# A change to a kernel

A Trainium2 kernel in raw Bass. Each change is traced through the code before it is run; then its result is given, and at the end why.

## The inputs

From the reference program:

~~~python
D_MODEL = 2048
BATCH = 1
SEQ = 256
DEPTH = 2
DEC_BATCH = 8
DEC_SEQ = 8
PAST_LEN = 2048
PAGE_SIZE = 128
N_MIXERS = 2
N_CONV_LAYERS = (DEPTH + 1) // 2
N_MLSTM_LAYERS = DEPTH // 2
CONV_WIDTH = 31
CONV_STATE = CONV_WIDTH - 1
N_HEADS = 8
DV_HEAD = D_MODEL // N_HEADS
DQK_HEAD = DV_HEAD // 2
CHUNK = 64
D_FF = -(-8 * D_MODEL // (3 * 256)) * 256
RMS_EPS = 1e-6
LN_EPS = 1e-5
kernel_name = 'hybrid_conformer_conv_mlstm_decoder_step'
_drawn_inputs = setup_inputs
def setup_inputs(seed: int = 0) -> dict:
    key = jax.random.key(seed)
    ks = iter(jax.random.split(key, 40))
    def nrm(shape, scale):
        return scale * jax.random.normal(next(ks), shape, jnp.float32)
    D = D_MODEL
    NC, NM = N_CONV_LAYERS, N_MLSTM_LAYERS
    HK = N_HEADS * DQK_HEAD
    HV = N_HEADS * DV_HEAD
    return {
        'x_prompt': nrm((BATCH, SEQ, D), 1.0),
        'x_sample': nrm((DEC_BATCH, DEC_SEQ, D), 1.0),
        'cache_conv': nrm((NC, DEC_BATCH, CONV_STATE, D), 0.5),
        'state_C': nrm((NM, DEC_BATCH, N_HEADS, DQK_HEAD, DV_HEAD), 0.3),
        'state_n': nrm((NM, DEC_BATCH, N_HEADS, DQK_HEAD), 0.3),
        'state_m': nrm((NM, DEC_BATCH, N_HEADS), 0.5),
        'conv_w_pw1': nrm((NC, D, 2 * D), D ** -0.5),
        'conv_b_pw1': nrm((NC, 2 * D), 0.02),
        'conv_w_dw': nrm((NC, CONV_WIDTH, D), CONV_WIDTH ** -0.5),
        'conv_b_dw': nrm((NC, D), 0.02),
        'conv_ln_g': 1.0 + nrm((NC, D), 0.05),
        'conv_ln_b': nrm((NC, D), 0.02),
        'conv_w_pw2': nrm((NC, D, D), D ** -0.5),
        'conv_b_pw2': nrm((NC, D), 0.02),
        'mlstm_w_q': nrm((NM, D, HK), D ** -0.5),
        'mlstm_w_k': nrm((NM, D, HK), D ** -0.5),
        'mlstm_w_v': nrm((NM, D, HV), D ** -0.5),
        'mlstm_w_o': nrm((NM, D, HV), D ** -0.5),
        'mlstm_w_i': nrm((NM, D, N_HEADS), D ** -0.5),
        'mlstm_b_i': -3.0 + nrm((NM, N_HEADS), 0.1),
        'mlstm_w_f': nrm((NM, D, N_HEADS), D ** -0.5),
        'mlstm_b_f': 3.0 + nrm((NM, N_HEADS), 0.1),
        'mlstm_g_norm': 1.0 + nrm((NM, HV), 0.05),
        'mlstm_w_out': nrm((NM, HV, D), HV ** -0.5),
        'ffn_w_gate': nrm((DEPTH, D, D_FF), D ** -0.5),
        'ffn_w_up': nrm((DEPTH, D, D_FF), D ** -0.5),
        'ffn_w_down': nrm((DEPTH, D_FF, D), D_FF ** -0.5),
        'norm_mix_pre': 1.0 + nrm((DEPTH, D), 0.05),
        'norm_mix_post': 1.0 + nrm((DEPTH, D), 0.05),
        'norm_ffn_pre': 1.0 + nrm((DEPTH, D), 0.05),
        'norm_ffn_post': 1.0 + nrm((DEPTH, D), 0.05),
    }
def setup_inputs(seed=0):
    import zlib
    import numpy as np
    out = dict(_drawn_inputs(seed))
    spreads = {}
    factors = {}
    for name, (base, spread) in spreads.items():
        noise = np.random.default_rng([zlib.crc32(name.encode()), seed]).standard_normal(out[name].shape)
        drawn = base * np.exp(spread * noise) if base else spread * noise
        out[name] = __import__('jax').numpy.asarray(drawn.astype(out[name].dtype))
    for name, factor in factors.items():
        out[name] = (out[name] * factor).astype(out[name].dtype)
    return out
~~~

## The kernel

This version passes the check below. Parts that the changes do not touch are left out, as marked.

~~~python
from contextlib import ExitStack
import concourse.bass as bass
from concourse import mybir
ALU = mybir.AluOpType
ACT = mybir.ActivationFunctionType
F32 = mybir.dt.float32
F32R = mybir.dt.float32r
P = 128
BIG = -1.0e30
AHEAD = 3
SLOTS = 4
BANKS = 4
class Phase:
    def __init__(self, name, units, groups, dmas):
        self.name, self.units, self.groups, self.dmas = name, units, groups, dmas
def plan(C, FC, H):
# ... lines 17 to 19 left out
    order = [Phase("pw1", C // 2, C // 2, 2), Phase("pw2", C // 2, C // 4, 2), *ups(0),
             Phase("qkv", C // 2, H, 3), Phase("o", C // 2, C // 4, 3), Phase("out", C // 2, C // 4, 2), *ups(1)]
    unit = group = landed = 0
    for p in order:
        p.unit0, p.group0, p.landed0 = unit, group, landed
# ... lines 25 to 41 left out
):
    _, TP, D = x_prompt.shape
    B, L, _ = x_sample.shape
    TS = B * L
    T = TP + TS
    C = D // P
    _, _, H, DK, DV = state_C.shape
    W = conv_w_dw.shape[1]
    TAIL = W - 1
    DFF = ffn_w_gate.shape[2]
    FC = DFF // P
    assert DK == P and DV == 2 * P and TP == 2 * P and TS <= 64 and C == 2 * H
# ... lines 54 to 59 stand in the diff
    up_first = {"up0a": 0, "up0b": segs[0] // 2, "up1a": FC // 2, "up1b": FC // 2 + segs[0] // 2}
    seg_of = {"a": 0, "b": segs[0]}
    sq_no = {"pw2": 0, "down0b": 1, "out": 2, "down1b": 3}
    sq_preps = ["pw1", "up0a", "qkv", "up1a"]
# ... lines 64 to 67 left out
    with ctx:
        def sem(name):
            return ctx.enter_context(nc.semaphore(name))
        at = [(nc.sbuf_base + 63) // 64 * 64]
        def sb(name, shape, dt=F32, place=None):
            size = 4
            for n in shape[1:]:
                size *= n
            where = at[0] if place is None else place[0]
            nxt = (where + size + 31) // 32 * 32
            if place is None:
                at[0] = nxt
            else:
                place[0] = nxt
            return nc.alloc_sbuf_tensor_at(name, list(shape), dt, offset=where)
# ... lines 83 to 88 stand in the diff
        hi = sb("hi", [P, SLOTS, 2, 512], F32R)
        lo = sb("lo", [P, SLOTS, 2, 512], F32R)
        shared_at = at[0]
        hh = sb("hh", [P, segs[0], T], F32R)
        hl = sb("hl", [P, segs[0], T], F32R)
        shared_end = at[0]
        vrows = sb("vrows", [P, 2, P])
        n_wdw = W * C
        vcol = sb("vcol", [P, 2 * P + n_wdw])
        ident = sb("ident", [P, P])
# ... lines 99 to 123 left out
        u_prm = sb("u_prm", [P, C, TAIL + TP], place=here)
# ... lines 125 to 127 left out
        wdw_rows = sb("wdw_rows", [P, 4, P], place=here)
# ... lines 129 to 163 left out
        PS = ctx.enter_context(nc.psum_tensor("PS", [P, 8, 512], F32))
        v_at = {}
        vec_dmas = []
# ... lines 167 to 172 left out
        for name, ap, n in (("b_pw1", conv_b_pw1, 2 * C), ("b_dw", conv_b_dw, C), ("ln_g", conv_ln_g, C),
                            ("ln_b", conv_ln_b, C), ("b_pw2", conv_b_pw2, C), ("g_mh", mlstm_g_norm, C)):
            v_at[name] = P + r0
            vec_dmas.append((r0, n, 1, ap.rearrange("l (c p) -> (l c) p", p=P)))
# ... lines 177 to 179 left out
        def vec(name, c, n=1):
            return vcol[:, bass.ds(c + v_at[name], n)]
        raw_in = [sem(f"raw_in{s}") for s in range(SLOTS)]
# ... lines 183 to 189 stand in the diff
        prep_sq, prep_hi, prep_lo, prep_sum = sem("prep_sq"), sem("prep_hi"), sem("prep_lo"), sem("prep_sum")
        stat_sum, stat_root, stat_inv, ln_step = sem("stat_sum"), sem("stat_root"), sem("stat_inv"), sem("ln_step")
        sums_clear = sem("sums_clear")
        br_out, br_sq, br_acc = sem("br_out"), sem("br_sq"), sem("br_acc")
        up_gate, up_silu, up_prod, up_hi, h_ready = (sem(n) for n in ("up_gate", "up_silu", "up_prod", "up_hi", "h_ready"))
        glu_in, glu_sig, glu_out, conv_step, conv_sq, conv_sum = (
            sem(n) for n in ("glu_in", "glu_sig", "glu_out", "conv_step", "conv_sq", "conv_sum"))
        u_packed, u_turned, u_copied, u_out = sem("u_packed"), sem("u_turned"), sem("u_copied"), sem("u_out")
        gate_mm, row_dve, row_act, row_turned, row_cols, n0_turned = (
            sem(n) for n in ("gate_mm", "row_dve", "row_act", "row_turned", "row_cols", "n0_turned"))
        masks_ready, w_if_ready = sem("masks_ready"), sem("w_if_ready")
        head_rows, tables, scores, kv_turned = sem("head_rows"), sem("tables"), sem("scores"), sem("kv_turned")
        decay_in, decay_exp, qw_ready, qn_ready = sem("decay_in"), sem("decay_exp"), sem("qw_ready"), sem("qn_ready")
        kw_ready, kw_seq_ready, v_ready, prob_ready = sem("kw_ready"), sem("kw_seq_ready"), sem("v_ready"), sem("prob_ready")
        den_done, den_abs, den_max, den_inv, num_done = (sem(n) for n in ("den_done", "den_abs", "den_max", "den_inv", "num_done"))
        hq_ready, hq_sq, hq_sum, hq_ln, hq_rs, hn_ready = (
            sem(n) for n in ("hq_ready", "hq_sq", "hq_sum", "hq_ln", "hq_rs", "hn_ready"))
        Cp_done, Cp_read, Cs_done, C_new, n_scaled, n_done = (
            sem(n) for n in ("Cp_done", "Cp_read", "Cs_done", "C_new", "n_scaled", "n_done"))
        o_exp, o_plus, o_gate = sem("o_exp"), sem("o_plus"), sem("o_gate")
        C_out, Cp_out, m_out, n_turned, n_copied, y_turned, y_copied, stored = (
            sem(n) for n in ("C_out", "Cp_out", "m_out", "n_turned", "n_copied", "y_turned", "y_copied", "stored"))
        def landed(phase, k, s):
            return phase.landed0 + 16 * phase.dmas * (k + 1)
        def bank_of(group):
            return (group % 2) * BANKS
        def wait_bank(eng, p, g, m):
            if m < BANKS - 1:
                eng.wait_ge(bank_done, g * 3 + (3 * p.group0 + m + 1))
            else:
                eng.wait_ge(units_used, g * p.units + (p.unit0 + p.units))
# ... lines 221 to 224 left out
        def weight_dmas(p, g, j, slot):
# ... lines 226 to 240 left out
            else:
                w, first = {"pw2": (conv_w_pw2[0], 0), "o": (mlstm_w_o[0], 0), "out": (mlstm_w_out[0], 0)}.get(
# ... lines 243 to 247 left out
                else:
                    yield raw[:, slot, 1, 0:256], w[:, 1, 0:256]
                    yield raw[:, slot, 1, 256:512], w[:, 1, 256:512]
        block = ctx.enter_context(nc.Block())
        @block.sync
        def _(sp):
            for t in range(2):
                sp.dma_start(x_rows[:, t, :], x_prompt[0, t * P:(t + 1) * P, :]).then_inc(x_in, 16)
# ... lines 256 to 271 stand in the diff
                        for j in range(p.units):
                            load(p, it * per + r, j, r * p.units + j, it * (per * p.units) + (p.unit0 + r * p.units + j))
# ... lines 274 to 285 stand in the diff
                            pattern=[[-1, P]], channel_multiplier=1).then_inc(consts_ready, 1)
            g.memset(ones[:, :], 1.0).then_inc(consts_ready, 1)
            g.memset(eps[:, 0:1], RMS_EPS).then_inc(consts_ready, 1)
            g.memset(eps[:, 1:2], LN_EPS).then_inc(consts_ready, 1)
            pool.dma_start(cache_rows[:, :, :], cache_conv[0].rearrange("(r b) t d -> (b t) r d", r=2)).then_inc(cache_in, 16)
            pool.dma_start(conv_sample[0, :, 0:TAIL - L, :], cache_conv[0, :, L:TAIL, :]).then_inc(stored, 16)
            def clear_sums(k, *sums):
                for s in sums:
                    last = g.memset(s[:, :], 0.0)
                last.then_inc(sums_clear, 1)
# ... lines 296 to 312 left out
            with nc.allow_non_contiguous_dma(reason="gate weights and states of a few bytes a row"):
                pool.dma_start(w_if[:, :, 0:H], mlstm_w_i[0].rearrange("(c p) h -> p c h", p=P)).then_inc(gates_in, 16)
                pool.dma_start(w_if[:, :, 32:32 + H], mlstm_w_f[0].rearrange("(c p) h -> p c h", p=P)).then_inc(gates_in, 16)
                pool.dma_start(b_gate[:, 0:1], mlstm_b_i.rearrange("l h -> h l")).then_inc(gates_in, 16)
# ... lines 317 to 332 left out
            last = g.affine_select(out=seg[:, :], in_=seg[:, :], compare_op=ALU.is_ge, fill=0.0, base=L - 1,
                                   pattern=[[L, B]], channel_multiplier=-1)
            last.then_inc(masks_ready, 1)
# ... lines 336 to 344 left out
            for b in range(B):
                pool.dma_start(conv_sample[0, b, TAIL - L:TAIL, :], u_rows[b * L:(b + 1) * L, 0, :]).then_inc(u_out, 16)
            pool.dma_start(conv_prompt[0, 0, :, :], u_rows[0:TAIL, 1, :]).then_inc(u_out, 16)
# ... lines 348 to 350 left out
            pool.dma_start(C0[:, :, :], state_C[0, :, 0, :, :].rearrange("b k v -> k b v")).then_inc(C0_in, 16)
# ... lines 352 to 361 left out
                pool.dma_start(m_sample[0].rearrange("b h -> h b"), m_row[:, TP + L - 1:T:L]).then_inc(m_out, 16)
            def states(h, last):
                pool.wait_ge(C_new, h * B + B)
# ... lines 365 to 370 stand in the diff
            with pool.Fori(0, H - 1) as h:
                states(h, False)
            states(H - 1, True)
            sum_prep("up1a", 4)
            pool.wait_ge(n_copied, 1)
            pool.dma_start(n_sample[0].rearrange("b h k -> (b h) k"), vrows[0:B * H, 0, :]).then_inc(stored, 16)
            pool.dma_start(n_prompt[0].rearrange("b h k -> (b h) k"), vrows[B * H:B * H + H, 0, :]).then_inc(stored, 16)
            pool.wait_ge(Cp_out, 16 * H)
            pool.wait_ge(C_out, 16 * H)
            pool.wait_ge(m_out, 32)
            for k in range(C // 4):
                cols = slice(512 * k, 512 * (k + 1))
                pool.wait_ge(y_copied, 3 * (k + 1))
                for t in range(2):
                    pool.dma_start(y_prompt[0, t * P:(t + 1) * P, cols], y_rows[:, t, cols]).then_inc(stored, 16)
                pool.dma_start(y_sample.rearrange("b t d -> (b t) d")[:, cols], y_rows[0:TS, 2, cols]).then_inc(stored, 16)
            pool.wait_ge(u_out, 16 * (B + 1))
            pool.wait_ge(stored, 16 * (3 + 3 * (C // 4)))
        def window(p, w, split, before):
            fixed = isinstance(w, int)
            for j in range(p.units):
# ... lines 392 to 397 stand in the diff
                    if u >= p.units * p.groups:
                        if p.name not in follows:
                            continue
                        q, r = follows[p.name], u - p.units * p.groups
                    split(q, r // SLOTS, (q.unit0 + r) % SLOTS, q.unit0 + r)
                else:
                    split(p, w * (p.units // SLOTS) + k // SLOTS, k % SLOTS, w * p.units + (p.unit0 + k))
            for f in before.get(p.units, []):
                f()
        @block.scalar
        def _(act):
# ... lines 409 to 415 stand in the diff
                act.wait_ge(stat_sum, k)
                for src, dst in pieces:
                    last = s.activation(dst, src, ACT.Sqrt, bias=eps[:, 0:1], scale=1.0 / D)
                    last.then_inc(stat_root, 1)
            def squares(p, local, group):
                b = bank_of(group)
                for m in range(BANKS):
                    chunk = local * BANKS + m
                    written = br_out if m < BANKS - 1 else banks_read
                    if p.name in ("pw2", "out"):
                        wait_bank(act, p, local, m)
                        if p.name == "pw2":
                            ins = s.activation(branch[:, chunk, :], PS[:, b + m, 0:T], ACT.Identity, bias=vec("b_pw2", chunk))
                        else:
                            ins = s.activation(branch[:, chunk, :], PS[:, b + m, 0:T], ACT.Copy)
                        ins.then_inc(written, 1)
# ... lines 432 to 434 left out
            def plain_out(p, local, group):
                wait_bank(act, p, local, BANKS - 1)
                b = bank_of(group)
                s.activation(branch[:, bass.ds(local * BANKS, BANKS), :], PS[:, bass.ds(b, BANKS), 0:T],
                             ACT.Copy).then_inc(banks_read, 1)
# ... lines 440 to 442 left out
            def up_second_half(e, chunk):
                act.wait_ge(up_prod, e + 1)
                s.activation(hh[:, bass.ds(chunk, 2), :], tB[:, :, :], ACT.Copy).then_inc(up_hi, 1)
            def glu(local):
                act.wait_ge(glu_in, local + 1)
                for i in range(2):
                    s.activation(tB[:, i, :], tB[:, i, :], ACT.Sigmoid,
                                 bias=vec("b_pw1", local * 2 + (C + i))).then_inc(glu_sig, 1)
# ... lines 451 to 457 stand in the diff
                q = C // 2 * prep_no[name] + j
                if name in ("pw1", "up0a", "qkv", "up1a"):
                    layer_norm = {"pw1": "mix_pre0", "up0a": "ffn_pre0", "qkv": "mix_pre1", "up1a": "ffn_pre1"}[name]
                    act.wait_ge(prep_front, q + 1)
                    k = C // 2 * sq_preps.index(name) + j
                    if k >= 2:
# ... lines 464 to 470 stand in the diff
                    for c in (2 * j, 2 * j + 1):
                        last = s.activation(branch[:, c, :], branch[:, c, :], ACT.Silu, bias=vec("ln_b", c),
                                            scale=vec("ln_g", c))
                    last.then_inc(prep_act, 1)
                    act.wait_ge(prep_act, j + 1)
                    s.activation(xh[:, 2 * j:2 * j + 2, :], branch[:, 2 * j:2 * j + 2, :], ACT.Copy).then_inc(prep_hi, 1)
                elif name == "out":
                    act.wait_ge(prep_front, q + 1)
                    s.activation(xh[:, 2 * j:2 * j + 2, :], hn[:, 2 * j:2 * j + 2, :], ACT.Copy).then_inc(prep_hi, 1)
# ... lines 480 to 482 left out
                return out
            def stat_rx(k, group):
# ... lines 485 to 494 stand in the diff
                    last = s.activation(u_smp[:, 2 * j + i, :, 0:TAIL], PS[:, 4 + j % 4, i * B * TAIL:(i + 1) * B * TAIL].rearrange(
                        "p (b t) -> p b t", b=B), ACT.Copy)
                last.then_inc(cache_ready, 1)
            before = preps("pw1", [lambda: stat_rx(1, 0)])
            for j in range(C // 2):
                before[j].append(lambda j=j: cache_turn(j))
            window(first, 0, split, before)
            p = first
# ... lines 503 to 507 left out
            def u_copies():
                act.wait_ge(banks_read, p.group0)
                for b in range(B):
                    last = s.activation(u_new[:, :, b * L:(b + 1) * L], u_smp[:, :, b, TAIL:TAIL + L], ACT.Copy)
                last.then_inc(u_packed, 1)
                for half in range(2):
                    for k in range(C // 4):
# ... lines 515 to 517 left out
                        s.activation(u_rows[0:n, half, 512 * k:512 * (k + 1)], PS[0:n, bank, :], ACT.Copy).then_inc(u_copied, 1)
# ... lines 519 to 521 left out
            before = preps("pw2")
# ... lines 523 to 549 left out
            def row_gates():
                act.wait_ge(row_dve, 4)
                s.activation(f_abs[:, :], f_abs[:, :], ACT.Exp, scale=-1.0).then_inc(row_act, 1)
# ... lines 553 to 559 left out
            def cell_top(h):
# ... lines 561 to 564 left out
                s.activation(v_tok[:, 0:2, :], PS[:, 5, :].rearrange("p (t v) -> p t v", t=2), ACT.Copy).then_inc(v_ready, 1)
# ... lines 566 to 570 left out
            def cell_norm(h):
                act.wait_ge(hq_sum, h + 1)
                s.activation(root[:, :], PS[:, 6, 0:T], ACT.Ln, bias=eps[:, 0:1], scale=1.0 / DV).then_inc(hq_ln, 1)
# ... lines 574 to 581 stand in the diff
            before = preps("qkv", [lambda: stat_rx(6, p.group0), row_gates])
            bank = BANKS * ((p.group0 - 1) % 2)
            before[0] = [lambda: squares(ph["down0b"], ph["down0b"].groups - 1, p.group0 - 1),
                         lambda: stat(5, (PS[:, bank, 0:T], root[:, :]))] + before[0]
            window(p, 0, split, before)
            with act.Fori(1, p.groups) as w:
                window(p, w, split, cell_before(w - 1))
            p = ph["o"]
            window(p, 0, split, cell_before(H - 1))
            def o_exps(local):
                act.wait_ge(banks_read, ph["o"].group0 + local + 1)
                s.activation(branch[:, bass.ds(local * BANKS, BANKS), :], branch[:, bass.ds(local * BANKS, BANKS), :],
                             ACT.Exp, scale=-1.0).then_inc(o_exp, 1)
# ... lines 595 to 603 left out
            act.wait_ge(Cp_out, 16 * H)
# ... lines 605 to 608 left out
            for k in range(C // 4):
                for t in range(3):
                    n = P if t < 2 else TS
                    act.wait_ge(y_turned, 3 * k + t + 1)
                    s.activation(y_rows[0:n, t, 512 * k:512 * (k + 1)], PS[0:n, (3 * k + t) % 8, :], ACT.Copy).then_inc(y_copied, 1)
        @block.vector
        def _(dve):
# ... lines 616 to 625 stand in the diff
                return t[:, :].rearrange("p (a t) -> p a t", a=1).broadcast_to([P, n, T])
            def add_squares(p, local):
                for m in range(BANKS):
# ... lines 629 to 657 left out
            def up_part3(e, chunk):
                dve.wait_ge(up_hi, e + 1)
                v.tensor_tensor(hl[:, bass.ds(chunk, 2), :], tB[:, :, :], hh[:, bass.ds(chunk, 2), :].bitcast(F32),
# ... lines 661 to 667 stand in the diff
                v.tensor_tensor(tB[:, :, :], PS[:, bass.ds(b + 2, 2), 0:T], wide(rx), ALU.mult).then_inc(glu_in, 1)
            def glu_out_part(local):
                for i in range(2):
                    c = local * 2 + i
                    dve.wait_ge(glu_sig, local * 2 + (i + 1))
                    v.scalar_tensor_tensor(out=u_prm[:, c, TAIL:TAIL + TP], in0=tA[:, i, 0:TP], scalar=vec("b_pw1", c),
                                           in1=tB[:, i, 0:TP], op0=ALU.add, op1=ALU.mult)
                    last = v.scalar_tensor_tensor(
# ... lines 676 to 678 left out
                last.then_inc(banks_read, 1)
            def conv_taps(local, group, taps):
                if taps[0] == 0:
                    dve.wait_ge(banks_read, group + 1)
                for j in taps:
                    for i in range(2):
# ... lines 685 to 691 stand in the diff
                                out = branch[:, c, TP:T].rearrange("p (b t) -> p b t", b=B)
                                u = u_smp[:, c, :, j:j + L]
                            if j == 0:
                                v.tensor_scalar(out, u, w_j, vec("b_dw", c), ALU.mult, ALU.add).then_inc(conv_step, 1)
                            else:
                                dve.wait_ge(conv_step, k - 3)
                                v.scalar_tensor_tensor(out=out, in0=u, scalar=w_j, in1=out, op0=ALU.mult,
                                                       op1=ALU.add).then_inc(conv_step, 1)
# ... lines 700 to 705 left out
            def prep_front_part(name, j):
                q = C // 2 * prep_no[name] + j
                two = slice(2 * j, 2 * j + 2)
                if name == "pw1":
                    for c in (2 * j, 2 * j + 1):
                        dve.wait_ge(x_turned, c + 1)
                        last = v.tensor_copy(x[:, c, :], PS[:, 4 + c % 4, 0:T])
                    last.then_inc(prep_front, 1)
                elif name in ("up0a", "qkv", "up1a", "end"):
# ... lines 715 to 718 left out
                    for c in (2 * j, 2 * j + 1):
                        last = v.scalar_tensor_tensor(out=x[:, c, :], in0=branch[:, c, :], scalar=vec(post, c),
                                                      in1=x[:, c, :], op0=ALU.mult, op1=ALU.add)
                    last.then_inc(prep_front, 1)
# ... lines 723 to 728 left out
            def prep_back_part(name, j):
                k = C // 2 * prep_no[name] + j
                dve.wait_ge(prep_hi, k + 1)
                two = slice(2 * j, 2 * j + 2)
                if name in ("pw2", "out"):
                    src = branch if name == "pw2" else hn
                    v.tensor_tensor(xl[:, two, :], src[:, two, :], xh[:, two, :].bitcast(F32), ALU.subtract).then_inc(prep_lo, 1)
                else:
                    pre = {"pw1": "mix_pre0", "up0a": "ffn_pre0", "qkv": "mix_pre1", "up1a": "ffn_pre1"}[name]
                    for c in (2 * j, 2 * j + 1):
                        last = v.scalar_tensor_tensor(out=xl[:, c, :], in0=x[:, c, :], scalar=vec(pre, c),
                                                      in1=xh[:, c, :].bitcast(F32), op0=ALU.mult, op1=ALU.subtract)
# ... lines 741 to 774 stand in the diff
                g = first.groups - 1
                glu_in_part(g, g)
                glu_out_part(g)
                conv_taps(g, g, range(W))
# ... lines 779 to 787 left out
                inverse(2, rp)
            window(p, 0, split, preps("pw2", first=[last_conv, ln_stats], then=[lambda: clear_acc()]))
            def squares_window(p, w):
# ... lines 791 to 800 stand in the diff
                a, da, b, db = (ph[f"{n}{l}{s_}"] for s_ in "ab" for n in ("up", "down"))
                window(a, 0, split, preps(f"up{l}a", first=[lambda: add_squares(prev, prev.groups - 1),
                                                           lambda: inverse(k_inv, rp)],
                                          then=[lambda: inverse(k_inv + 1, rx)]))
                for up, down in ((a, da), (b, db)):
# ... lines 806 to 813 left out
                    last = up_window(up.groups)
# ... lines 815 to 822 left out
            def steps():
                k = [0]
                def link(ins):
                    k[0] += 1
                    ins.then_inc(row_dve, 1)
# ... lines 828 to 853 left out
                cols = lambda r, k: PS[0:r, 5, k:k + 3 * H].rearrange("p (t h) -> p t h", t=3)
# ... lines 855 to 910 left out
            def cell_norm(h):
                dve.wait_ge(hq_rs, h + 1)
                for i in range(2):
                    last = v.scalar_tensor_tensor(out=hn[:, h * 2 + i, :], in0=hq[:, i, :],
                                                  scalar=vec("g_mh", h * 2 + i), in1=root[:, :], op0=ALU.mult, op1=ALU.mult)
                last.then_inc(hn_ready, 1)
# ... lines 917 to 919 left out
                dve.wait_ge(Cp_read, h + 1)
                v.tensor_tensor(n_head(n_new), tC[:, 0, 0:B], Cn_prm[:, DV:DV + B], ALU.add)
                v.tensor_copy(n_new[:, bass.ds(h + B * H, 1)], Cn_prm[:, DV + B:DV + B + 1]).then_inc(n_done, 1)
            def cell_state(h, pair):
                dve.wait_ge(Cs_done, h * (B // 2) + (pair + 1))
                for i in range(2):
                    b = 2 * pair + i
                    v.scalar_tensor_tensor(out=C0[:, b, :], in0=C0[:, b, :], scalar=g_state[:, b:b + 1],
                                           in1=PS[:, 5 + 2 * (pair % 2), i * DV:(i + 1) * DV], op0=ALU.mult, op1=ALU.add).then_inc(C_new, 1)
# ... lines 929 to 932 left out
            before = preps("qkv", first=[lambda: add_branch(ph["down0b"], ph["down0b"].groups - 1, p.group0 - 1),
                                         lambda: inverse(5, rp)], then=[lambda: inverse(6, rx), steps])
# ... lines 935 to 944 stand in the diff
                wait_bank(dve, ph["o"], local, 3)
                v.tensor_tensor(branch[:, four, :], PS[:, 0:BANKS, 0:T], wide(rx, BANKS), ALU.mult).then_inc(banks_read, 1)
# ... lines 947 to 952 left out
            for w in range(1, p.groups):
                if w == 2:
                    dve.wait_ge(n_turned, 1)
                    v.tensor_copy(vrows[0:B * H + H, 0, :], PS[0:B * H + H, 7, 0:P]).then_inc(n_copied, 1)
# ... lines 957 to 964 left out
            dve.wait_ge(Cp_out, 16 * H)
            ffn(1, 7, ph["out"])
            db = ph["down1b"]
            add_branch(db, db.groups - 1, db.group0 + db.groups - 1)
            inverse(9, rp)
            for j in range(C // 2):
                prep_front_part("end", j)
# ... lines 972 to 979 stand in the diff
                    cols = slice(m * P, (m + 1) * P)
# ... lines 981 to 986 stand in the diff
                    if last_unit and m < BANKS - 1:
                        ins.then_inc(bank_done, 1)
                ins.then_inc(units_used, 1)
            def group(p, g, before=None, single=False, rep=0):
                before = before or {}
                glob = g + p.group0
                rhs = (hh, hl) if p.name[:4] == "down" else (xh, xl)
                b = 0 if single else bank_of(glob)
                if not isinstance(g, int) or glob >= 2:
                    pe.wait_ge(banks_read, glob if single else glob - 1)
                for j in range(p.units):
                    for f in before.get(j, []):
# ... lines 999 to 1005 stand in the diff
                start = 0
                if first is not None:
                    group(p, 0, first, single)
                    start = 1
                with pe.Fori(start, p.groups) as g:
                    group(p, g, None, single)
# ... lines 1012 to 1018 stand in the diff
                pe.wait_ge(prep_sum, C * (sq_preps.index(name) + 1))
                sum_over_features(PS[:, b, T:512], accA[:, 0:cut], start=True, stop=True)
# ... lines 1021 to 1023 left out
                sum_over_features(PS[:, BANKS * ((g - 1) % 2), 0:T], acc[:, :], start=True, stop=True).then_inc(stat_sum, 1)
            def prep_windows(name, then=()):
                out = {j: [lambda j=j: wait_preps(name, j)] for j in range(C // 2)}
# ... lines 1027 to 1039 stand in the diff
                if c >= 4:
                    pe.wait_ge(prep_front, (c - 4) // 2 + 1)
                cols = slice(c * P, (c + 1) * P)
# ... lines 1043 to 1048 stand in the diff
                    pe.wait_ge(prep_front, C // 2)
                if j >= 4:
                    pe.wait_ge(cache_ready, j - 3)
                half = B // 2 * TAIL
                for i in range(2):
                    c = 2 * j + i
                    for r in range(2):
                        ins = turn(PS[:, 4 + j % 4, (2 * i + r) * half:(2 * i + r + 1) * half], cache_rows[:, r, c * P:(c + 1) * P],
                                   ident[0:half, 0:half])
                ins.then_inc(cache_turned, 1)
            p = ph["pw1"]
# ... lines 1060 to 1068 stand in the diff
            pe.wait_ge(u_packed, 1)
            for half in range(2):
                for k in range(C // 4):
                    bank = (k + BANKS * (1 - half) + BANKS * (p.group0 % 2)) % 8
                    for i in range(4):
                        c = 4 * k + i
                        if half == 0:
                            ins = turn(PS[0:TS, bank, i * P:(i + 1) * P], u_new[:, c, :], ident[:, :])
                        else:
                            ins = turn(PS[0:TAIL, bank, i * P:(i + 1) * P], u_prm[:, c, TP:TP + TAIL], ident[:, :])
                    ins.then_inc(u_turned, 1)
# ... lines 1080 to 1085 left out
            def ffn(l, no):
# ... lines 1087 to 1091 left out
                group(da, 0, {j: [lambda j=j: wait_h(a, j)] for j in range(da.units)})
# ... lines 1093 to 1095 left out
                with pe.Fori(0, db.groups // 2) as it:
                    group(db, it * 2, {j: [lambda j=j: wait_h(b_, j)] for j in range(db.units)}, rep=0)
# ... lines 1098 to 1101 left out
            def gates():
                pe.wait_ge(w_if_ready, 2)
                for c in range(C):
                    ins = mm(PS[0:40, 6, 0:T], w_if[:, c, :], x[:, c, :], start=(c == 0), stop=(c == C - 1), skip_group_check=True)
                ins.then_inc(gate_mm, 1)
            def turn_rows():
                pe.wait_ge(row_act, 3)
                for k0, src in ((0, c_row), (3 * H, gr_row)):
                    for t in range(3):
                        n = P if t < 2 else TS
                        turn(PS[0:n, 5, k0 + t * H:k0 + (t + 1) * H], src[:, t * P:t * P + n], ident[0:H, 0:H])
# ... lines 1113 to 1120 stand in the diff
                mm(PS[:, 7, TP:TP + P], kT[:, P:TP], qT[:, P:TP], start=False, stop=True, skip_group_check=True)
                mm(PS[0:TS, 7, 3 * P:3 * P + TS], kT[:, TP:T], qT[:, TP:T], start=False, stop=True, skip_group_check=True).then_inc(scores, 1)
                for t in range(2):
                    turn(PS[:, 4, t * P:(t + 1) * P], kT[:, t * P:(t + 1) * P], ident[:, :])
# ... lines 1125 to 1130 left out
                turn(PS[0:TS, 6, T + TS:T + TS + P], kT[:, TP:T], ident[:, :]).then_inc(kv_turned, 1)
            def cell_num(h):
# ... lines 1133 to 1136 left out
                pe.wait_ge(C0_in, h * 16 + 16)
# ... lines 1138 to 1143 left out
                mm(PS[:, 7, 0:T], ones[0:H, :], rows_h[:, T + TS:2 * T + TS], start=True, stop=True,
                   skip_group_check=True).then_inc(den_done, 1)
                for i in range(2):
                    cols = slice(i * P, (i + 1) * P)
                    intra(4 + i, lambda t, n: v_tok[0:n, t, cols])
                    for b in range(B):
                        ins = mm(PS[:, 4 + i, TP + b * L:TP + (b + 1) * L], C0[:, b, cols], qw[:, b * L:(b + 1) * L],
                                 start=False, stop=True, skip_group_check=True)
                ins.then_inc(num_done, 1)
            def state_pair(h, pair):
                for i in range(2):
                    ins = mm(PS[:, 5 + 2 * (pair % 2), i * DV:(i + 1) * DV], kw_seq[:, 2 * pair + i, :], v_tok[0:TS, 2, :],
# ... lines 1156 to 1191 left out
            end = ph["down1b"].group0 + ph["down1b"].groups
            stat_post(3, end)
            for k in range(C // 4):
                pe.wait_ge(prep_front, C // 2 * prep_no["end"] + 2 * k + 2)
                for t in range(3):
# ... lines 1197 to 1200 left out
                    for c in range(4):
                        ins = turn(PS[0:n, i % 8, c * P:(c + 1) * P], x[:, 4 * k + c, t * P:t * P + n], ident[:, :])
# ... lines 1203 to 1231 left out
~~~

## The check

Each version is built for the chip and then run in the instruction-level simulator with its race detector on. The run must end, and the outputs must be finite and agree with the reference within bounds. A version can fail by a data race, a semaphore race, a deadlock, NaN or inf, wrong values, a read of memory that it has not written, or a refusal by the build. The simulator fills memory that was never written with NaN and refuses most reads of bytes that still belong to an earlier tile.

## Change 1, to the kernel above

~~~diff
--- before.py
+++ after.py
@@ -54,6 +54,7 @@
     RMS_EPS, LN_EPS = 1e-6, 1e-5
     phases, n_units, segs = plan(C, FC, H)
     ph = {p.name: p for p in phases}
+    UNSPLIT = ph["pw1"].units * ph["pw1"].groups
     follows = {p.name: q for p, q in zip(phases, phases[1:])}
     PREPS = ["pw1", "pw2", "up0a", "qkv", "out", "up1a", "end"]
     prep_no = {name: i for i, name in enumerate(PREPS)}
@@ -83,6 +84,8 @@
         x = sb("x", [P, C, T])
         xh = sb("xh", [P, C, T], F32R)
         xl = sb("xl", [P, C, T], F32R)
+        xg = sb("xg", [P, C, T], place=[at[0] - 2 * C * T * 4])
+        assert at[0] % 32 == 0 and (C * T * 4) % 32 == 0
         branch_at = [at[0]]
         branch = sb("branch", [P, C, T])
         raw = sb("raw", [P, SLOTS, 2, 512])
@@ -183,7 +186,7 @@
         hi_done, lo_done, units_used = sem("hi_done"), sem("lo_done"), sem("units_used")
         bank_done = sem("bank_done")
         banks_read = sem("banks_read")
-        x_in, vec_in, cache_in, gates_in, C0_in = (sem(n) for n in ("x_in", "vec_in", "cache_in", "gates_in", "C0_in"))
+        x_in, vec_in, wdw_in, cache_in, gates_in, C0_in = (sem(n) for n in ("x_in", "vec_in", "wdw_in", "cache_in", "gates_in", "C0_in"))
         consts_ready, vec_turned, vec_ready = sem("consts_ready"), sem("vec_turned"), sem("vec_ready")
         x_turned, cache_turned, cache_ready = sem("x_turned"), sem("cache_turned"), sem("cache_ready")
         prep_scaled, prep_front, prep_act = sem("prep_scaled"), sem("prep_front"), sem("prep_act")
@@ -256,16 +259,19 @@
             sp.dma_start(x_rows2[:, :], x_sample.rearrange("b t d -> (b t) d")).then_inc(x_in, 16)
             def load(p, g, j, k_in_phase, n):
                 slot = j % SLOTS if p.units % SLOTS == 0 else k_in_phase % SLOTS
-                if p.unit0 or not isinstance(n, int) or n >= SLOTS:
-                    sp.wait_ge(lo_done, n - (SLOTS - 1))
+                if p is ph["pw1"] or isinstance(n, int) and n < UNSPLIT + SLOTS:
+                    if not isinstance(n, int) or n >= SLOTS:
+                        sp.wait_ge(units_used, n - (SLOTS - 1))
+                else:
+                    sp.wait_ge(lo_done, n - (SLOTS - 1 + UNSPLIT))
                 for dst, src in weight_dmas(p, g, j, slot):
                     sp.dma_start(dst, src).then_inc(raw_in[slot], 16)
             for p in phases:
                 per = 1 if p.units % SLOTS == 0 else 2
                 first = 0
-                if p.unit0 == 0:
+                if p.name in ("pw1", "pw2"):
                     for j in range(p.units):
-                        load(p, 0, j, j, j)
+                        load(p, 0, j, j, p.unit0 + j)
                     first = 1
                 with sp.Fori(first, p.groups // per) as it:
                     for r in range(per):
@@ -274,12 +280,6 @@
         @block.gpsimd
         def _(pool):
             g = nc.gpsimd
-            for r, n, k, src in vec_dmas:
-                pool.dma_start(vrows[r:r + n, k, :], src).then_inc(vec_in, 16)
-            wdw = conv_w_dw[0].rearrange("j (c p) -> (j c) p", p=P)
-            for k in range(4):
-                n = min(P, n_wdw - k * P)
-                pool.dma_start(wdw_rows[0:n, k, :], wdw[k * P:k * P + n, :]).then_inc(vec_in, 16)
             g.memset(ident[:, :], 0.0).then_inc(consts_ready, 1)
             pool.wait_ge(consts_ready, 1)
             g.affine_select(out=ident[:, :], in_=ident[:, :], compare_op=ALU.not_equal, fill=1.0, base=0,
@@ -365,6 +365,7 @@
                 pool.wait_ge(Cp_read, h + 1)
                 pool.dma_start(C_prompt[0, 0, bass.ds(h, 1), :, :].rearrange("h k v -> k (h v)"), Cn_prm[:, 0:DV]).then_inc(Cp_out, 16)
                 pool.dma_start(C_sample[0, :, bass.ds(h, 1), :, :].rearrange("b h k v -> k (b h) v"), C0[:, :, :]).then_inc(C_out, 16)
+                pool.wait_ge(Cp_out, h * 16 + 16)
                 pool.wait_ge(C_out, h * 16 + 16)
                 if not last:
                     pool.dma_start(C0[:, :, :], state_C[0, :, bass.ds(h + 1, 1), :, :].rearrange("b h k v -> k (b h) v")).then_inc(C0_in, 16)
@@ -392,6 +393,8 @@
                 for f in before.get(j, []):
                     f()
                 k = j + AHEAD
+                if p is ph["pw1"] and not (fixed and w * p.units + k >= UNSPLIT):
+                    continue
                 if fixed:
                     u = w * p.units + k
                     q, r = p, u
@@ -409,7 +412,7 @@
             s = nc.scalar
             def split(p, quad, slot, n):
                 act.wait_ge(raw_in[slot], landed(p, quad, slot))
-                if not isinstance(n, int) or n >= SLOTS:
+                if not isinstance(n, int) or n >= UNSPLIT + SLOTS:
                     act.wait_ge(units_used, n - (SLOTS - 1))
                 s.activation(hi[:, slot, :, :], raw[:, slot, :, :], ACT.Copy).then_inc(hi_done, 1)
             def stat(k, *pieces):
@@ -451,7 +454,7 @@
             def conv_squares(local):
                 for i in range(2):
                     c = local * 2 + i
-                    act.wait_ge(conv_step, local * (4 * W) + 4 * W)
+                    act.wait_ge(conv_step, local * (4 * W) + (4 * W + 1))
                     act.wait_ge(conv_sum, local * 4 + 2)
                     s.activation(sq[:, 0, i, :], branch[:, c, :], ACT.Square).then_inc(conv_sq, 1)
             def prep(name, j):
@@ -464,7 +467,8 @@
                         act.wait_ge(prep_sum, 2 * k - 2)
                     s.activation(sq[:, j % 2, :, :], x[:, 2 * j:2 * j + 2, :], ACT.Square).then_inc(prep_sq, 1)
                     for c in (2 * j, 2 * j + 1):
-                        last = s.activation(xh[:, c, :], x[:, c, :], ACT.Copy, scale=vec(layer_norm, c))
+                        last = s.activation((xg if name == "pw1" else xh)[:, c, :], x[:, c, :], ACT.Copy,
+                                            scale=vec(layer_norm, c))
                     last.then_inc(prep_hi, 1)
                 elif name == "pw2":
                     act.wait_ge(prep_front, q + 1)
@@ -485,10 +489,15 @@
                 b = BANKS * (group % 2)
                 cut = 512 - T
                 stat(k, (PS[:, b, T:512], root[:, 0:cut]), (PS[:, b + 1, T:2 * T - cut], root[:, cut:T]))
+            for r, n, k, src in vec_dmas:
+                act.dma_start(vrows[r:r + n, k, :], src).then_inc(vec_in, 16)
+            wdw = conv_w_dw[0].rearrange("j (c p) -> (j c) p", p=P)
+            for k in range(4):
+                n = min(P, n_wdw - k * P)
+                act.dma_start(wdw_rows[0:n, k, :], wdw[k * P:k * P + n, :]).then_inc(wdw_in, 16)
             act.wait_ge(consts_ready, 5)
+            act.wait_ge(vec_ready, 1)
             first = ph["pw1"]
-            for n in range(AHEAD):
-                split(first, 0, n, n)
             def cache_turn(j):
                 act.wait_ge(cache_turned, j + 1)
                 for i in range(2):
@@ -574,8 +583,6 @@
                 act.wait_ge(hq_ln, h + 1)
                 s.activation(root[:, :], root[:, :], ACT.Exp, scale=-0.5).then_inc(hq_rs, 1)
                 act.wait_ge(Cp_done, h + 1)
-                act.wait_ge(Cp_out, h * 16)
-                act.wait_ge(n_done, h)
                 s.activation(Cn_prm[:, :], PS[:, 4, 0:DV + B + 1], ACT.Copy).then_inc(Cp_read, 1)
             def cell_before(h):
                 return {1: [lambda: cell_top(h)], 3: [lambda: cell_den(h)], 4: [lambda: cell_norm(h)]}
@@ -616,10 +623,10 @@
             v = nc.vector
             done = [None]
             def split(p, quad, slot, n):
-                dve.wait_ge(hi_done, n + 1)
+                dve.wait_ge(hi_done, n + (1 - UNSPLIT))
                 v.tensor_tensor(lo[:, slot, :, :], raw[:, slot, :, :], hi[:, slot, :, :].bitcast(F32),
                                 ALU.subtract).then_inc(lo_done, 1)
-                done[0] = n + 1
+                done[0] = n + (1 - UNSPLIT)
             def fence():
                 dve.wait_ge(lo_done, done[0])
             def wide(t, n=2):
@@ -661,7 +668,7 @@
                                 ALU.subtract).then_inc(h_ready, 1)
             def glu_in_part(local, group):
                 b = bank_of(group)
-                fence()
+                dve.wait_ge(conv_step, local * (4 * W) + 1)
                 wait_bank(dve, ph["pw1"], local, 1)
                 v.tensor_tensor(tA[:, :, :], PS[:, bass.ds(b, 2), 0:T], wide(rx), ALU.mult)
                 wait_bank(dve, ph["pw1"], local, 3)
@@ -685,7 +692,7 @@
                         c = local * 2 + i
                         w_j = vec("w_dw", c + j * C)
                         for part in range(2):
-                            k = local * (4 * W) + (4 * j + 2 * i + part)
+                            k = local * (4 * W) + (4 * j + 2 * i + part + 1)
                             if part == 0:
                                 out, u = branch[:, c, 0:TP], u_prm[:, c, j:j + TP]
                             else:
@@ -741,34 +748,35 @@
                     last.then_inc(prep_lo, 1)
             def preps(name, first=(), then=()):
                 n = C // 2
-                out = {j: [lambda j=j: prep_back_part(name, j)] for j in range(n)}
+                out = {j: [lambda j=j: prep_back_part(name, j)] if name != "pw1" else [] for j in range(n)}
                 if name != "pw1":
                     for j in range(n):
                         out[max(0, j - 1)].insert(min(j, 1) if j < 2 else 0, lambda j=j: prep_front_part(name, j))
                 out[0] = list(first) + out[0]
                 out[n] = out.get(n, []) + list(then)
                 return out
-            for k in range(2):
+            def vec_columns(k):
                 dve.wait_ge(vec_turned, k + 1)
                 n = P + vec_rows[1] if k == 0 else n_wdw
-                v.tensor_copy(vcol[:, (0 if k == 0 else 2 * P):(0 if k == 0 else 2 * P) + n], PS[:, k, 0:n]).then_inc(vec_ready, 1)
-            dve.wait_ge(vec_ready, 2)
+                at_ = 0 if k == 0 else 2 * P
+                v.tensor_copy(vcol[:, at_:at_ + n], PS[:, k, 0:n]).then_inc(vec_ready, 1)
+            vec_columns(0)
             first = ph["pw1"]
             for j in range(C // 2):
                 prep_front_part("pw1", j)
-            for n in range(AHEAD):
-                split(first, 0, n, n)
+            vec_columns(1)
+            dve.wait_ge(vec_ready, 2)
             def zero_past():
                 dve.wait_ge(x_turned, C)
-                v.memset(u_prm[:, :, 0:TAIL], 0.0)
+                v.memset(u_prm[:, :, 0:TAIL], 0.0).then_inc(conv_step, 1)
             window(first, 0, split, preps("pw1", then=[zero_past, lambda: inverse(1, rx)]))
             p = first
             dve.wait_ge(cache_ready, C // 2)
             with dve.Fori(1, p.groups - 1) as w:
-                done[0] = w * p.units + (p.unit0 + AHEAD)
+                done[0] = w * p.units + (p.unit0 + AHEAD - UNSPLIT)
                 window(p, w, split, conv_before(w - 1, w + (p.group0 - 1)))
             for w in range(p.groups - 1, p.groups):
-                done[0] = w * p.units + (p.unit0 + AHEAD)
+                done[0] = w * p.units + (p.unit0 + AHEAD - UNSPLIT)
                 window(p, w, split, conv_before(w - 1, w + (p.group0 - 1)))
             p = ph["pw2"]
             def last_conv():
@@ -791,10 +799,10 @@
                 return {0: [lambda: add_squares(p, w - 1)]}
             def looped(p, make):
                 with dve.Fori(1, p.groups - 1) as w:
-                    done[0] = w * p.units + (p.unit0 + AHEAD)
+                    done[0] = w * p.units + (p.unit0 + AHEAD - UNSPLIT)
                     window(p, w, split, make(w))
                 w = p.groups - 1
-                done[0] = w * p.units + (p.unit0 + AHEAD)
+                done[0] = w * p.units + (p.unit0 + AHEAD - UNSPLIT)
                 window(p, w, split, make(w))
             looped(p, lambda w: squares_window(p, w))
             def ffn(l, k_inv, prev):
@@ -935,10 +943,10 @@
             before[6].append(w_if_scale)
             window(p, 0, split, before)
             with dve.Fori(1, p.groups) as w:
-                done[0] = w * p.units + (p.unit0 + AHEAD)
+                done[0] = w * p.units + (p.unit0 + AHEAD - UNSPLIT)
                 window(p, w, split, cell_before(w - 1, w + (p.group0 - 1)))
             p = ph["o"]
-            done[0] = p.unit0 + AHEAD
+            done[0] = p.unit0 + AHEAD - UNSPLIT
             window(p, 0, split, cell_before(H - 1, p.group0 - 1))
             def o_out(local, group):
                 four = slice(local * BANKS, (local + 1) * BANKS)
@@ -972,8 +980,11 @@
         @block.tensor
         def _(pe):
             mm, turn = nc.tensor.matmul, nc.tensor.transpose
-            def unit(p, g_bank, j, slot, n, rhs_hi, rhs_lo):
-                pe.wait_ge(lo_done, n + 1)
+            def unit(p, g_bank, j, slot, quad, n, rhs_hi, rhs_lo):
+                if p is ph["pw1"]:
+                    pe.wait_ge(raw_in[slot], landed(p, quad, slot))
+                else:
+                    pe.wait_ge(lo_done, n + (1 - UNSPLIT))
                 last_unit = j == p.units - 1
                 for m in range(BANKS):
                     out = PS[:, g_bank + m, 0:T]
@@ -981,6 +992,9 @@
                     for kk in range(2):
                         k = 2 * j + kk
                         begin, end = k == 0, last_unit and kk == 1
+                        if p is ph["pw1"]:
+                            ins = mm(out, raw[:, slot, kk, cols], xg[:, k, :], start=begin, stop=end, skip_group_check=True)
+                            continue
                         mm(out, hi[:, slot, kk, cols], rhs_hi[:, k, :], start=begin, stop=False, skip_group_check=True)
                         mm(out, hi[:, slot, kk, cols], rhs_lo[:, k, :], start=False, stop=False, skip_group_check=True)
                         ins = mm(out, lo[:, slot, kk, cols], rhs_hi[:, k, :], start=False, stop=end, skip_group_check=True)
@@ -999,7 +1013,7 @@
                         f()
                     u = rep * p.units + j
                     n = g * p.units + (p.unit0 + j)
-                    unit(p, b, j, u % SLOTS, n, *rhs)
+                    unit(p, b, j, u % SLOTS, g * (p.units // SLOTS) + j // SLOTS, n, *rhs)
                 for f in before.get(p.units, []):
                     f()
             def phase(p, first=None, single=False):
@@ -1012,7 +1026,10 @@
             def sum_over_features(out, src, **kw_):
                 return mm(out, ones[:, :], src, skip_group_check=True, **kw_)
             def wait_preps(name, j):
-                pe.wait_ge(prep_lo, C // 2 * prep_no[name] + j + 1)
+                if name == "pw1":
+                    pe.wait_ge(prep_hi, j + 1)
+                else:
+                    pe.wait_ge(prep_lo, C // 2 * (prep_no[name] - 1) + j + 1)
             def stat_rx(name, g):
                 b = BANKS * (g % 2)
                 cut = 512 - T
@@ -1027,13 +1044,9 @@
                 out[C // 2] = list(then)
                 return out
             pe.wait_ge(consts_ready, 5)
-            pe.wait_ge(vec_in, 16 * (len(vec_dmas) + 4))
+            pe.wait_ge(vec_in, 16 * len(vec_dmas))
             for k in range(2):
                 ins = turn(PS[:, 0, k * P:k * P + vec_rows[k]], vrows[0:vec_rows[k], k, :], ident[0:vec_rows[k], 0:vec_rows[k]])
-            ins.then_inc(vec_turned, 1)
-            for k in range(4):
-                n = min(P, n_wdw - k * P)
-                ins = turn(PS[:, 1, k * P:k * P + n], wdw_rows[0:n, k, :], ident[0:n, 0:n])
             ins.then_inc(vec_turned, 1)
             pe.wait_ge(x_in, 16 * 3)
             for c in range(C):
@@ -1043,6 +1056,11 @@
                 for t in range(2):
                     turn(PS[:, 4 + c % 4, t * P:(t + 1) * P], x_rows[:, t, cols], ident[:, :])
                 turn(PS[:, 4 + c % 4, TP:T], x_rows2[:, cols], ident[0:TS, 0:TS]).then_inc(x_turned, 1)
+            pe.wait_ge(wdw_in, 16 * 4)
+            for k in range(4):
+                n = min(P, n_wdw - k * P)
+                ins = turn(PS[:, 1, k * P:k * P + n], wdw_rows[0:n, k, :], ident[0:n, 0:n])
+            ins.then_inc(vec_turned, 1)
             def cache_turn(j):
                 if j == 0:
                     pe.wait_ge(cache_in, 16)
@@ -1060,9 +1078,11 @@
             before = prep_windows("pw1", [lambda: stat_rx("pw1", 0)])
             for j in range(C // 2):
                 before[j].append(lambda j=j: cache_turn(j))
+            pe.wait_ge(vec_ready, 2)
             group(p, 0, before)
             pe.wait_ge(cache_ready, C // 2)
-            with pe.Fori(1, p.groups) as g:
+            group(p, 1)
+            with pe.Fori(2, p.groups) as g:
                 group(p, g)
             p = ph["pw2"]
             pe.wait_ge(banks_read, p.group0)
@@ -1113,8 +1133,6 @@
                 turn(PS[:, 5, 6 * H:6 * H + B * H], n0_rows[:, :], ident[0:B * H, 0:B * H]).then_inc(row_turned, 1)
             def cell_top(h):
                 pe.wait_ge(head_rows, h + 1)
-                pe.wait_ge(C_new, h * B)
-                pe.wait_ge(Cp_read, h)
                 mm(PS[:, 6, 0:T + TS], ones[0:H, :], rows_h[:, 0:T + TS], start=True, stop=True, skip_group_check=True).then_inc(tables, 1)
                 pe.wait_ge(banks_read, h + (ph["qkv"].group0 + 1))
                 mm(PS[:, 7, 0:TP], kT[:, 0:P], qT[:, 0:TP], start=True, stop=True, skip_group_check=True)
~~~

### Trace

1. Hunks in order.
 - `UNSPLIT` = pw1 units × groups = 8·8 = 64.
 - `xg` (F32) is placed over existing bytes. `wdw_in` is a new semaphore.
 - SP: the waits before `raw` loads, and pw2's first group unrolled.
 - Pool: vector DMAs removed, plus a `Cp_out` wait before the `C0` reload.
 - `window` skips pw1 splits.
 - ACT: `split` threshold, `conv_squares` count, `xg` target, vector DMAs, first splits removed, two waits dropped in `cell_norm`.
 - DVE: counts less 64, `conv_step` shifted by one, the fence in `glu_in_part` replaced, `vec_columns` reordered.
 - PE: fp32 pw1 matmuls, `prep_lo` rebased, `wdw` turns moved, group 1 unrolled, two waits dropped in `cell_top`.

2. Address of `xg`. T = 256+64 = 320 and C = 16, so C·T·4 = 20480 bytes, a multiple of 32. `at[0] - 2 * C * T * 4` is the start of `xh`, and `xg` covers exactly `xh`. ACT writes it as `xg` in prep "pw1" and PE reads it as `xg`. Could pw2's `xh` overwrite it too early? That write needs the normalised `branch`, whose statistics need every conv group, each read after its PE group. The last pw1 matmul precedes the write.

3. Operands. `mm(out, raw[...], xg[...])` has F32 on both sides, 128 weight columns and 320 moving columns. The output is one bank slice of 1280 bytes. `gates()` already multiplies F32 `w_if` by F32 `x`. Product hi·hi+hi·lo+lo·hi becomes one fp32 product, so no term is lost.

4. Loads and `raw` in pw1. Units 0..3 load freely. Unit 4 waits `units_used` ≥ 1, so unit 0 has released slot 0. Unit 37 waits 34, so unit 33 is done. Unit 63 waits 60. PE waits `raw_in[slot]` ≥ 32·(quad+1), with quad = 2g + j//4. For g=0, j=5 that is quad 1, value 64, slot 1. For g=7, j=7 it is quad 15, value 512. A slot's next pair is issued only after PE releases it, so the full count is exact and not mixed with a later DMA.

5. Transition. pw2 begins at n=64. Loads 64..67 wait `units_used` 61..64, which are units 60..63. Load 68 waits `lo_done` ≥ 68−67 = 1, the split of unit 64. The unrolled loop uses `p.unit0 + j`, and `Fori` starts at 1 of 4 groups, so nothing is loaded twice.

6. Splits. In a fixed window w=7, j=5,6,7 give 56+8..10 = 64..66, passed to pw2 with r=0..2. ACT skips the `units_used` wait for n<68, correct because `hi` slots are fresh. Unit 68 waits 65. DVE waits `hi_done` n−63: 1 for unit 64. PE waits `lo_done` 1 likewise. ACT's last pw1 window lies in left-out lines; DVE's is visibly fixed at 7, and nothing printed contradicts the same on ACT. Can ACT stall PE at j=5? PE's group 7 needs only `banks_read` ≥ 6 and raw data, so unit 60 finishes.

7. Prep counts. `prep_hi` still counts pw1's eight parts. `prep_back_part` for pw2 waits 9.., consistent. `prep_lo` lacks pw1's eight; `wait_preps` uses prep_no−1, so pw2 waits 1..8 and up0a 9..16. For pw1 PE waits `prep_hi` j+1, given on the later of the two columns.

8. Vector constants. ACT issues the DMAs. PE waits all of `vec_in`, turns to bank 0, later waits `wdw_in` 64 and turns to bank 1. x turns with c≥4 wait `prep_front`; DVE runs those before `vec_columns(1)`, so no cycle arises. Group 0 overwrites banks 0 and 1 only after `vec_ready` 2. ACT reads `vec(...)` of the first columns after `vec_ready` 1. `zero_past` follows DVE's `vec_turned` 2, so overlaid staging rows are no longer read.

9. `conv_step`. `zero_past` adds 1. Tap index i now has k=i+1 and waits k−3 = i−2, meaning memset plus steps up to i−4, the same accumulator's previous tap. First group, j=1: k=5, wait 2, step 0. `conv_squares` at local 0 waits 125 = 1+124; local 7 waits 993. `glu_in_part` at local 1 waits 125, all of group 0's taps, so `tA` and `tB` are free.

10. Does losing the fence expose `rx`? `inverse(1, rx)` is issued after the memset, so `conv_step` ≥ 1 does not cover it. The body of `inverse` is left out. At the tail, `inverse(9, rp)` is followed by `prep_front_part("end", j)` with no new split that a fence could use, which points to a wait of its own through `stat_inv`. The suspicion has no printed support. `done[0]` is None in pw1's window 0, yet no printed line there calls `fence`.

11. `cell_norm` loses `Cp_out` ≥ 16h and `n_done`. For h=1: Pool, in `states(0)`, waits `Cp_out` 16, then loads `C0`; PE's `cell_num(1)` waits `C0_in` 32; ACT writes `Cn_prm` after `hq_sum` 2 and `Cp_done` 2. The DMA read is ordered. DVE's read of `Cn_prm` for head 0 precedes its head 1 `hq` work, which also leads to `hq_sum`. The Trainium skill's GPSIMD and VectorE pages put VectorE's queue at strict FIFO, and the increments here ride on later instructions.

12. `cell_top` loses `C_new` ≥ hB and `Cp_read` ≥ h. Bank 7 and the later writes to 4 and 5 follow `banks_read` ≥ group0+h+1. DVE receives the group number in `cell_before`, so its evacuation of group h follows its state reads of h−1 and its `Cp_read` wait. Bank 6 is written earlier, guarded by `head_rows` h+1; its producer is left out. If DVE makes it in the same cell, the preceding `Cp_read` wait closes the ACT `Ln` read of bank 6. No printed line shows otherwise.

13. PE group 1 unrolled: glob 1 waits for no `banks_read`, where the old wait was for 0. Banks 4..7 are free after `cache_ready` 8. Group 2 waits `banks_read` ≥ 1. `bank_done` and `units_used` still attach to the last `ins`, since `continue` leaves it set.

14. Forecast: all printed counts agree. The riskiest new access is the bank 6 table write in `cell_top`, closed by `head_rows` following DVE's work on the previous head; next is the `Cn_prm` rewrite, closed by Pool's `Cp_out` wait through `C0_in`. A pass is expected, with the residual risk being a race in those cell lines.

Verdict before the run: it passes the check (chance of passing: 77 in 100).

### Result

The version passed the check.

## Why change 1 passed

A near version failed with a data race:

~~~text
PsumBankConflict: PSUM bank conflict (core 0): DVE READ(PS) and the earlier PE WRITE(PS) both use PSUM bank 1, partitions 0-31, and nothing orders them: the earlier instruction is PE instruction #62 and engine DVE is only synchronized with PE instructions through #54.
Prior Instruction I-8894 :  PE Matmult out=[dt.float32@PS_set+512:[[4096, 128], [1, 320]]] in=[dt.float32@xg_52_set+320:[[5120, 128], [1, 320]], dt.float32@raw_54_set+640:[[4096, 128], [1, 128]]] start_tensor_calc=False stop_tensor_calc=False tile_size=(128, 128) tile_position=(0, 0) 
[cut]
~~~

From that version to this one:

~~~diff
--- before.py
+++ after.py
@@ -1079,4 +1079,5 @@
             for j in range(C // 2):
                 before[j].append(lambda j=j: cache_turn(j))
+            pe.wait_ge(vec_ready, 2)
             group(p, 0, before)
             pe.wait_ge(cache_ready, C // 2)
~~~

The tightest place is PSUM bank 1 at start-up. PE turns the depthwise weights into it, `vec_columns(1)` copies them out on DVE, and pw1 group 0 then accumulates there.

The old kernel copied both banks before any prep, and PE waited for `prep_lo`, which DVE issues after those copies. Now `wait_preps` waits for ACT's `prep_hi`, which needs from DVE only `vec_ready` 1 and `prep_front`, and DVE raises both before `vec_columns(1)`. Without a further wait PE may write bank 1 before or during the copy. `pe.wait_ge(vec_ready, 2)` ahead of `group(p, 0, before)` orders it.

The near version lacks exactly that line. Counting PE instructions: 2 vector turns, 48 x turns and 4 weight turns make 54, the point DVE is synchronized through. Four cache turns and the matmuls for m=0 (two) and m=1 (two) make 62. Its operands, `xg` +320 and `raw` +640, are k=1 and kk=1 with m=1, in bank 1. The message cuts off the DVE instruction; it is likely the `vcol` copy.

The deciding rule is the message's: two engines on one bank need an order. The PSUM page agrees. Overwriting uncopied weights would also give wrong taps; not run.

On a chip. No chip run of this version is shown, and a pass in the simulator leaves that open.

The trace in hindsight. Step 8 decided it: "Group 0 overwrites banks 0 and 1 only after `vec_ready` 2" is the line the near version lacks. Step 14 misplaced the risk: "riskiest new access is the bank 6 table write"; the shown fault is group 0's write to bank 1. Step 11 misattributes: "GPSIMD and VectorE pages put VectorE's queue at strict FIFO"; the TensorE and PSUM pages state that. Steps 10, 11 and 12 rested on left-out lines: the body of `inverse`, DVE's `hq` work and the `head_rows` producer. The pass settles those orderings for the checker only. The recounted values, among them 512, 125 and 993, hold.

To carry over. When a consumer's wait moves from one engine's semaphore to another's, and a copy out of PSUM moves later, check which earlier reads the old wait also covered, bank by bank.
